# Regrouping the retention score matmuls by head parity, with their decay multiplies and background-queue entries

A Trainium2 kernel in Tile, reviewed for correctness before it was run.

## The reference

~~~python
import jax, jax.numpy as jnp
from jax import lax
import numpy as np
D_MODEL = 1024
BATCH = 1
SEQ = 256
DEPTH = 2
MIX_WIDTH = D_MODEL // 2
RET_HEADS = 4
RET_V_DIM = MIX_WIDTH // RET_HEADS
RET_QK_DIM = RET_V_DIM // 2
RET_CHUNK = 128
SC_WIDTH = MIX_WIDTH
SC_KERNEL = 3
CF_WIDTH = MIX_WIDTH
CF_KERNEL = 31
N_BRANCH = 3
D_FF = int(round(8 * D_MODEL / 3 / 256)) * 256
FFN_KERNEL = 3
ROPE_BASE = 10000.0
EPS = 1e-6
IN_SIZES = [RET_HEADS * RET_QK_DIM, RET_HEADS * RET_QK_DIM, MIX_WIDTH, MIX_WIDTH,
            SC_WIDTH, SC_WIDTH, SC_WIDTH, CF_WIDTH, CF_WIDTH, N_BRANCH * D_MODEL]
IN_WIDTH = sum(IN_SIZES)
kernel_name = "hybrid_retention_shortconv_conformer_gated_block"
def rmsnorm(x, g):
    xf = x.astype(jnp.float32)
    y = xf * lax.rsqrt(jnp.mean(xf * xf, axis=-1, keepdims=True) + EPS)
    return (y * g.astype(jnp.float32)).astype(x.dtype)
def layernorm(x, g, b):
    xf = x.astype(jnp.float32)
    mu = jnp.mean(xf, axis=-1, keepdims=True)
    xc = xf - mu
    y = xc * lax.rsqrt(jnp.mean(xc * xc, axis=-1, keepdims=True) + EPS)
    return (y * g.astype(jnp.float32) + b.astype(jnp.float32)).astype(x.dtype)
def causal_dwconv(x, w, b=None):
    K, C = w.shape
    xp = jnp.pad(x, ((0, 0), (K - 1, 0), (0, 0)))
    y = lax.conv_general_dilated(xp, w.astype(x.dtype)[:, None, :], window_strides=(1,),
                                 padding='VALID', dimension_numbers=('NWC', 'WIO', 'NWC'),
                                 feature_group_count=C)
    if b is not None:
        y = y + b.astype(x.dtype)
    return y
def rotary(x, pos):
    half = x.shape[-1] // 2
    inv = ROPE_BASE ** (-jnp.arange(half, dtype=jnp.float32) / half)
    ang = pos.astype(jnp.float32)[:, None] * inv[None, :]
    cos = jnp.cos(ang)[None, :, None, :]
    sin = jnp.sin(ang)[None, :, None, :]
    x1, x2 = x[..., :half], x[..., half:]
    return jnp.concatenate([x1 * cos - x2 * sin, x2 * cos + x1 * sin], axis=-1)
def retention_chunkwise(q, k, v):
    B, S, H, dk = q.shape
    dv = v.shape[-1]
    C = RET_CHUNK
    N = S // C
    gamma = 1.0 - jnp.exp2(-5.0 - jnp.arange(H, dtype=jnp.float32))
    log_g = jnp.log(gamma)
    i = jnp.arange(C, dtype=jnp.float32)
    diff = i[:, None] - i[None, :]
    decay = jnp.where(diff[None] >= 0,
                      jnp.exp(jnp.maximum(diff, 0.0)[None] * log_g[:, None, None]), 0.0)
    zeta = jnp.exp((C - 1.0 - i)[None, :] * log_g[:, None])
    xi = jnp.exp((i + 1.0)[None, :] * log_g[:, None])
    chunk_decay = jnp.exp(C * log_g)
    def chunks(t):
        return t.reshape(B, N, C, H, t.shape[-1]).transpose(0, 3, 1, 2, 4)
    qc, kc, vc = chunks(q), chunks(k), chunks(v)
    scores = jnp.einsum('bhncd,bhnmd->bhncm', qc, kc) * decay[None, :, None]
    o_inner = jnp.einsum('bhncm,bhnme->bhnce', scores, vc)
    kv = jnp.einsum('bhnmd,bhnme->bhnde', kc * zeta[None, :, None, :, None], vc)
    def step(R, kv_n):
        return chunk_decay[None, :, None, None] * R + kv_n, R
    _, R_prev = lax.scan(step, jnp.zeros((B, H, dk, dv), jnp.float32), jnp.moveaxis(kv, 2, 0))
    R_prev = jnp.moveaxis(R_prev, 0, 2)
    o_cross = jnp.einsum('bhncd,bhnde->bhnce', qc, R_prev) * xi[None, :, None, :, None]
    return (o_inner + o_cross).transpose(0, 2, 3, 1, 4).reshape(B, S, H, dv)
def head_groupnorm(o):
    mu = jnp.mean(o, axis=-1, keepdims=True)
    oc = o - mu
    return oc * lax.rsqrt(jnp.mean(oc * oc, axis=-1, keepdims=True) + EPS)
def setup_inputs(seed: int = 0) -> dict:
    key = jax.random.key(seed)
    ks = jax.random.split(key, 20)
    f32 = jnp.float32
    def w(k, shape, fan_in):
        return jax.random.normal(k, shape, f32) * (fan_in ** -0.5)
    def gain(k, shape):
        return 1.0 + 0.02 * jax.random.normal(k, shape, f32)
    def small(k, shape):
        return 0.01 * jax.random.normal(k, shape, f32)
    L = DEPTH
    return {
        "x": jax.random.normal(ks[0], (BATCH, SEQ, D_MODEL), f32),
        "norm_mix_pre": gain(ks[1], (L, D_MODEL)),
        "norm_mix_post": gain(ks[2], (L, D_MODEL)),
        "norm_ffn_pre": gain(ks[3], (L, D_MODEL)),
        "norm_ffn_post": gain(ks[4], (L, D_MODEL)),
        "w_in": w(ks[5], (L, D_MODEL, IN_WIDTH), D_MODEL),
        "w_ret_out": w(ks[6], (L, MIX_WIDTH, D_MODEL), MIX_WIDTH),
        "sc_conv_w": w(ks[7], (L, SC_KERNEL, SC_WIDTH), SC_KERNEL),
        "w_sc_out": w(ks[8], (L, SC_WIDTH, D_MODEL), SC_WIDTH),
        "cf_conv_w": w(ks[9], (L, CF_KERNEL, CF_WIDTH), CF_KERNEL),
        "cf_conv_b": small(ks[10], (L, CF_WIDTH)),
        "cf_ln_g": gain(ks[11], (L, CF_WIDTH)),
        "cf_ln_b": small(ks[12], (L, CF_WIDTH)),
        "w_cf_out": w(ks[13], (L, CF_WIDTH, D_MODEL), CF_WIDTH),
        "w_o": w(ks[14], (L, D_MODEL, D_MODEL), D_MODEL),
        "w_up": w(ks[15], (L, D_MODEL, 2 * D_FF), D_MODEL),
        "ffn_conv_w": w(ks[16], (L, FFN_KERNEL, 2 * D_FF), FFN_KERNEL),
        "w_down": w(ks[17], (L, D_FF, D_MODEL), D_FF),
    }
def reference(x, norm_mix_pre, norm_mix_post, norm_ffn_pre, norm_ffn_post, w_in, w_ret_out,
              sc_conv_w, w_sc_out, cf_conv_w, cf_conv_b, cf_ln_g, cf_ln_b, w_cf_out, w_o,
              w_up, ffn_conv_w, w_down):
    B, S, D = x.shape
    dt = x.dtype
    pos = jnp.arange(S)
    split_idx = [int(c) for c in np.cumsum(IN_SIZES)[:-1]]
    for l in range(DEPTH):
        h = rmsnorm(x, norm_mix_pre[l])
        proj = h @ w_in[l].astype(dt)
        (q, k, v, g_ret, sc_b, sc_c, sc_x, cf_a, cf_b, gate_logits) = jnp.split(proj, split_idx, axis=-1)
        qh = rotary(q.astype(jnp.float32).reshape(B, S, RET_HEADS, RET_QK_DIM), pos)
        kh = rotary(k.astype(jnp.float32).reshape(B, S, RET_HEADS, RET_QK_DIM), pos) * (RET_QK_DIM ** -0.5)
        vh = v.astype(jnp.float32).reshape(B, S, RET_HEADS, RET_V_DIM)
        o = head_groupnorm(retention_chunkwise(qh, kh, vh)).reshape(B, S, MIX_WIDTH).astype(dt)
        y_ret = (jax.nn.silu(g_ret) * o) @ w_ret_out[l].astype(dt)
        u = causal_dwconv(sc_c * sc_x, sc_conv_w[l])
        y_sc = (sc_b * u) @ w_sc_out[l].astype(dt)
        glu = cf_a * jax.nn.sigmoid(cf_b)
        c = causal_dwconv(glu, cf_conv_w[l], cf_conv_b[l])
        c = jax.nn.silu(layernorm(c, cf_ln_g[l], cf_ln_b[l]))
        y_cf = c @ w_cf_out[l].astype(dt)
        gates = jax.nn.sigmoid(gate_logits).reshape(B, S, N_BRANCH, D)
        merged = gates[:, :, 0] * y_ret + gates[:, :, 1] * y_sc + gates[:, :, 2] * y_cf
        x = x + rmsnorm(merged @ w_o[l].astype(dt), norm_mix_post[l])
        h = rmsnorm(x, norm_ffn_pre[l])
        up = causal_dwconv(h @ w_up[l].astype(dt), ffn_conv_w[l])
        gate, val = jnp.split(up, 2, axis=-1)
        f = (jax.nn.silu(gate) * val) @ w_down[l].astype(dt)
        x = x + rmsnorm(f, norm_ffn_post[l])
    return x
_drawn_inputs = setup_inputs
def setup_inputs(seed=0):
    import zlib
    import numpy as np
    out = dict(_drawn_inputs(seed))
    spreads = {}
    factors = {'norm_ffn_post': 3.177, 'cf_conv_b': 2.687, 'cf_ln_b': 8.0, 'cf_ln_g': 3.803}
    for name, (base, spread) in spreads.items():
        noise = np.random.default_rng([zlib.crc32(name.encode()), seed]).standard_normal(out[name].shape)
        drawn = base * np.exp(spread * noise) if base else spread * noise
        out[name] = __import__('jax').numpy.asarray(drawn.astype(out[name].dtype))
    for name, factor in factors.items():
        out[name] = (out[name] * factor).astype(out[name].dtype)
    return out
~~~

## The kernel before

This version failed with a data race:

~~~text
PsumBankConflict: PSUM bank conflict (core 0): PE WRITE(ac_500) and the earlier PE WRITE(ac_500) both use PSUM bank 7, partitions 0-31, and nothing orders them: the earlier instruction is PE instruction #193 and engine PE is only synchronized with PE instructions through #114. PSUM collision: two Tensor Engine matmuls from different row tiles (stationary operands at SBUF partitions 0 and 64, tiling mode 64x128) write the same PSUM bank quadrant (partitions 0-127 and 0-127) without ordering. The PE array runs different row tiles of one tiling mode concurrently; on trn2 this is NRT error 1004 (PSUM_COLLISION) at 4 or more fp32 columns per matmul and silently wrong sums at 1-2 columns. Order the two with a semaphore wait, or put them on different banks. (neuron-cc's scheduler fences such pairs, in a pass concourse does not run; Tile serializes the accesses to each PSUM bank.)
Prior Instruction I-501 :  PE Matmult wait:S[Activation_49]>=29 out=[dt.float32@ac_500_set:[[512, 128], [1, 256]]] in=[dt.float32@big_188_set:[[1152, 64], [1, 256]], dt.float32@big_188_set+512:[[1152, 64], [1, 128]]] start_tensor_calc=True stop_tensor_calc=True tile_size=(64, 128) tile_position=(0, 0) 
Current Instruction I-502 :  PE Matmult out=[dt.float32@ac_500_set+256:[[512, 128], [1, 256]]] in=[dt.float32@big_188_set+73728:[[1152, 64], [1, 256]], dt.float32@big_188_set+74240:[[1152, 64], [1, 128]]] start_tensor_calc=True stop_tensor_calc=True tile_size=(64, 128) tile_position=(64, 0)  update:S[PE_49]+=2
~~~

~~~python
from contextlib import ExitStack
import numpy as np
import concourse.bass as bass
import concourse.tile as tile
from concourse import mybir
from concourse._compat import with_exitstack
F32 = mybir.dt.float32
F32R = mybir.dt.float32r
AF = mybir.ActivationFunctionType
ALU = mybir.AluOpType
P = 128
D = 1024
S = 256
NT = S // P
L = 2
MW = 512
H = 4
DK = 64
DV = 128
FF = 2816
KC = 31
KS = 3
EPS = 1e-6
NKT = D // P
NFB = FF // P
NPAIR = FF // 256
UNITS = 142
OFF_V, OFF_G = 512, 1024
OFF_SB, OFF_SC, OFF_SX = 1536, 2048, 2560
OFF_A, OFF_B, OFF_GATE = 3072, 3584, 4096
PW_SC = 0
PW_CF = PW_SC + 4 * KS
PW_CB = PW_CF + 4 * KC
PW_LG = PW_CB + 4
PW_LB = PW_LG + 4
PW_FF = PW_LB + 4
PW = PW_FF + 2 * NFB * KS
C_COS = 0
C_SIN = C_COS + NT * 32
C_DEC = C_SIN + NT * 64
C_ID = C_DEC + H * S
CW = C_ID + P
NB = 7
NRAW = 4
LOOK = 5
class Weights:
    def __init__(self, tc, wpool, rpool, w):
        self.tc, self.nc = tc, tc.nc
        self.wpool, self.rpool, self.w = wpool, rpool, w
        self.n = w.shape[0]
        self.raw, self.hi, self.lo = {}, {}, {}
        self.nd = self.np_ = self.cur = 0
        self.live = []
    def _dma(self, upto):
        while self.nd <= min(upto, self.n - 1):
            r = self.rpool.tile([P, 1024], F32, name="raw", tag="raw")
            self.nc.sync.dma_start(out=r, in_=self.w[self.nd])
            self.raw[self.nd] = r
            self.nd += 1
    def pump(self, upto):
        oldest = self.live[0] if self.live else self.cur
        while self.np_ <= min(upto, oldest + NB - 1, self.n - 1):
            i = self.np_
            self._dma(i + NRAW - 1)
            r = self.raw.pop(i)
            hi = self.wpool.tile([P, 1024], F32R, name="whi", tag="whi")
            lo = self.wpool.tile([P, 1024], F32R, name="wlo", tag="wlo")
            self.nc.scalar.activation(out=hi, in_=r, func=AF.Copy)
            self.nc.vector.tensor_tensor(out=lo, in0=r, in1=hi.bitcast(F32), op=ALU.subtract)
            self.hi[i], self.lo[i] = hi, lo
            self.np_ += 1
    def get(self):
        i = self.cur
        self.live.append(i)
        self.cur += 1
        self.pump(i + LOOK)
        return i, self.hi[i], self.lo[i]
    def rel(self, i):
        self.live.remove(i)
        del self.hi[i], self.lo[i]
        self.pump(self.cur - 1 + LOOK)
@with_exitstack
def block_kernel(ctx: ExitStack, tc: tile.TileContext, x, w, gains, par, cst, out):
    nc = tc.nc
    PS = bass.MemoryType.PSUM
    const = ctx.enter_context(tc.tile_pool(name="const", bufs=1))
    rpool = ctx.enter_context(tc.tile_pool(name="rpool", bufs=NRAW))
    wpool = ctx.enter_context(tc.tile_pool(name="wpool", bufs=NB))
    actp = ctx.enter_context(tc.tile_pool(name="actp", bufs=13))
    big = ctx.enter_context(tc.tile_pool(name="big", bufs=9))
    gp = ctx.enter_context(tc.tile_pool(name="gp", bufs=2))
    sp = ctx.enter_context(tc.tile_pool(name="sp", bufs=5))
    tiny = ctx.enter_context(tc.tile_pool(name="tiny", bufs=8))
    mmp = ctx.enter_context(tc.tile_pool(name="mmp", bufs=4, space=PS))
    acp = ctx.enter_context(tc.tile_pool(name="acp", bufs=4, space=PS))
    W = Weights(tc, wpool, rpool, w)
    def act_t():
        return actp.tile([P, 2, 2, S], F32R, name="act", tag="act")
    def big_t(shape):
        n = int(np.prod(shape))
        t = big.tile([P, 1152], F32, name="big", tag="big")
        v = t[:, :n]
        if len(shape) == 2:
            v = v.rearrange("p (a b) -> p a b", b=shape[1])
        return v
    def sm_t():
        return sp.tile([P, 512], F32, name="sm", tag="sm")
    def tn_t(n=2):
        t = tiny.tile([P, 8], F32, name="tn", tag="tn")
        return t[:, :n]
    def mm_t():
        return mmp.tile([P, 512], F32, name="mm", tag="mm")
    def ac_t():
        return acp.tile([P, 512], F32, name="ac", tag="ac")
    def v2(t):
        return t.rearrange("p (a b) -> p a b", b=S)
    def v4(t):
        return t.rearrange("p (a b) -> p a b", b=P)
    def split(src, hi, lo):
        nc.scalar.activation(out=hi, in_=src, func=AF.Copy)
        nc.vector.tensor_tensor(out=lo, in0=src, in1=hi.bitcast(F32), op=ALU.subtract)
    xs = const.tile([P, NT, D], F32, name="xs")
    cs = const.tile([P, CW], F32, name="cs")
    ps_ = const.tile([P, L * PW], F32, name="par")
    mhalf = const.tile([P, 8], F32, name="mhalf")
    ones = const.tile([P, P], F32, name="ones")
    for t in range(NT):
        nc.sync.dma_start(out=xs[:, t, :], in_=x[t * P:(t + 1) * P, :])
    def load_gain(l, k):
        g = gp.tile([P, D], F32, name="gain", tag="gain")
        nc.sync.dma_start(out=g, in_=gains[l, k:k + 1, :].broadcast_to([P, D]))
        return g
    g_pre0 = load_gain(0, 0)
    nc.sync.dma_start(out=cs, in_=cst)
    nc.sync.dma_start(out=ps_, in_=par)
    nc.vector.memset(mhalf, -0.5)
    nc.vector.memset(ones, 1.0 / MW)
    ident = cs[:, C_ID:C_ID + P]
    cos = [cs[:, C_COS + 32 * t:C_COS + 32 * (t + 1)] for t in range(NT)]
    sin = [cs[:, C_SIN + 64 * t:C_SIN + 64 * (t + 1)].rearrange("p (a b) -> p a b", b=32)
           for t in range(NT)]
    dec = cs[:, C_DEC:C_DEC + H * S].rearrange("p (h n) -> p h n", n=S)
    def rsq(ss, n=1):
        r = tn_t(n)
        nc.gpsimd.tensor_tensor(out=r, in0=ss, in1=mhalf[:, :n], op=ALU.pow)
        return r
    def sum_sq(src2):
        ss = tn_t(2)
        for j, s in enumerate(src2):
            junk = sm_t()
            nc.scalar.activation(out=junk, in_=s, func=AF.Square, scale=1.0 / 32.0,
                                 accum_out=ss[:, j:j + 1])
        s1 = tn_t(1)
        nc.vector.tensor_scalar(out=s1, in0=ss[:, 0:1], scalar1=ss[:, 1:2], scalar2=EPS,
                                op0=ALU.add, op1=ALU.add)
        return s1
    def hb(ap, j):
        return ap[:, j * 512:(j + 1) * 512]
    def new_hT():
        return [act_t().rearrange("p k h (t n) -> p t k h n", n=P) if False else
                actp.tile([P, NT, 2, 2, P], F32R, name="act", tag="act") for _ in range(4)]
    def prenorm(t, gain, hT):
        xt = xs[:, t, :]
        xg = big_t([D])
        for j in range(2):
            nc.vector.tensor_tensor(out=hb(xg, j), in0=hb(xt, j), in1=hb(gain, j), op=ALU.mult)
        r = rsq(sum_sq([hb(xt, 0), hb(xt, 1)]))
        diag = sp.tile([P, P], F32, name="diag", tag="diag", bufs=2)
        nc.vector.tensor_scalar(out=diag, in0=ident, scalar1=r, scalar2=None, op0=ALU.mult)
        for b in range(2):
            pt = mm_t()
            for k in range(4):
                nc.tensor.matmul(pt[:, k * P:(k + 1) * P],
                                 xg[:, (4 * b + k) * P:(4 * b + k + 1) * P], diag,
                                 start=True, stop=True)
            pv = v4(pt)
            for q in range(2):
                tl = hT[2 * b + q]
                split(pv[:, 2 * q:2 * q + 2, :], tl[:, t, :, 0, :], tl[:, t, :, 1, :])
    def postnorm(t, acc, gain):
        r_src = sum_sq(acc)
        pg = big_t([D])
        for j in (1, 0):
            nc.vector.tensor_tensor(out=hb(pg, j), in0=acc[j], in1=hb(gain, j), op=ALU.mult)
        r = rsq(r_src)
        for j in range(2):
            nc.vector.scalar_tensor_tensor(out=hb(xs[:, t, :], j), in0=hb(pg, j), scalar=r,
                                           in1=hb(xs[:, t, :], j), op0=ALU.mult, op1=ALU.add)
    def rhs_h(hT, kt, hl):
        return hT[kt // 2][:, :, kt % 2, hl, :]
    def lhs_h(hT, kt, hl, t):
        return hT[kt // 2][:, t, kt % 2, hl, :]
    def ws_block(hT, o):
        i, wh, wl = W.get()
        o = o.rearrange("p (t n) -> p t n", n=P)
        for kt in range(NKT):
            for hl in range(2):
                nc.tensor.matmul(o, wh[:, kt * P:(kt + 1) * P], rhs_h(hT, kt, hl),
                                 start=(kt == 0 and hl == 0), stop=False)
        for kt in range(NKT):
            nc.tensor.matmul(o, wl[:, kt * P:(kt + 1) * P], rhs_h(hT, kt, 0),
                             start=False, stop=(kt == NKT - 1))
        W.rel(i)
    bgq = []
    def bg(budget):
        while bgq and budget > 0:
            c, f = bgq.pop(0)
            f()
            budget -= c
    def ws_pair(hT, budget=0.0):
        pt = mm_t()
        for b in range(2):
            ws_block(hT, pt[:, b * S:(b + 1) * S])
            bg(budget)
        return pt
    def y_pair(mid, budget=0.0):
        pt = mm_t()
        i, wh, wl = W.get()
        for b in range(2):
            o = pt[:, b * S:(b + 1) * S]
            for kt in range(4):
                m = mid[kt // 2]
                s = slice(kt * 256 + b * P, kt * 256 + (b + 1) * P)
                for hl in range(2):
                    nc.tensor.matmul(o, wh[:, s], m[:, kt % 2, hl, :],
                                     start=(kt == 0 and hl == 0), stop=False)
            for kt in range(4):
                m = mid[kt // 2]
                s = slice(kt * 256 + b * P, kt * 256 + (b + 1) * P)
                nc.tensor.matmul(o, wl[:, s], m[:, kt % 2, 0, :], start=False, stop=(kt == 3))
        W.rel(i)
        bg(budget)
        return pt
    def xs_unit(u, hT, acc, t, first, last):
        i, wh, wl = u
        for j in range(2):
            kt = 2 * first_k[i] + j
            s = slice(j * 512, (j + 1) * 512)
            nc.tensor.matmul(acc, lhs_h(hT, kt, 0, t), wh[:, s], start=(first and j == 0), stop=False)
            nc.tensor.matmul(acc, lhs_h(hT, kt, 1, t), wh[:, s], start=False, stop=False)
            nc.tensor.matmul(acc, lhs_h(hT, kt, 0, t), wl[:, s], start=False, stop=(last and j == 1))
    first_k = {}
    def down_unit(u, fl, acc, t, first, last):
        i, wh, wl = u
        lh, ll = fl
        tsl = slice(t * P, (t + 1) * P)
        for j in range(2):
            nc.tensor.matmul(acc[j], lh[:, tsl], hb(wh, j), start=first, stop=False)
        for j in range(2):
            nc.tensor.matmul(acc[j], lh[:, tsl], hb(wl, j), start=False, stop=False)
        for j in range(2):
            nc.tensor.matmul(acc[j], ll[:, tsl], hb(wh, j), start=False, stop=last)
    def layer(l, hT, g_post, nxt):
        pb = l * PW
        def pp(c):
            return ps_[:, pb + c:pb + c + 1]
        v_s = big_t([NT, 512])
        gs = big_t([NT, 512])
        qkT = big_t([4, S])
        def get_xs(k):
            u = W.get()
            first_k[u[0]] = k
            return u
        def rotary(t, ps):
            a = sm_t()
            b = sm_t()
            r = sm_t()
            pv = ps.rearrange("p (h two d) -> p h two d", two=2, d=32)
            bv = b.rearrange("p (h two d) -> p h two d", two=2, d=32)
            nc.vector.tensor_tensor(out=a.rearrange("p (h d) -> p h d", d=32),
                                    in0=ps.rearrange("p (h d) -> p h d", d=32),
                                    in1=cos[t].unsqueeze(1).broadcast_to([P, 16, 32]), op=ALU.mult)
            for z in range(2):
                nc.vector.tensor_tensor(out=bv[:, :, z, :], in0=pv[:, :, 1 - z, :],
                                        in1=sin[t][:, z:z + 1, :].broadcast_to([P, 8, 32]),
                                        op=ALU.mult)
            nc.vector.tensor_tensor(out=r, in0=a, in1=b, op=ALU.add)
            pt = mm_t()
            for k in range(4):
                nc.tensor.transpose(out=pt[:, k * P:(k + 1) * P], in_=r[:, k * P:(k + 1) * P],
                                    identity=ident)
            nc.scalar.activation(out=qkT[:, :, t * P:(t + 1) * P], in_=v4(pt), func=AF.Copy)
        qa = [ac_t(), ac_t()]
        va = [ac_t(), ac_t()]
        uq = [get_xs(k) for k in range(2)]
        for k in range(2):
            xs_unit(uq[k], hT, qa[0], 0, k == 0, False)
        uq += [get_xs(k) for k in range(2, 4)]
        for k in range(2, 4):
            xs_unit(uq[k], hT, qa[0], 0, False, k == 3)
        uv = [get_xs(k) for k in range(2)]
        for k in range(2):
            xs_unit(uv[k], hT, va[0], 0, k == 0, False)
        for k in range(4):
            xs_unit(uq[k], hT, qa[1], 1, k == 0, k == 3)
            W.rel(uq[k][0])
        rotary(0, qa[0])
        for k in range(2):
            xs_unit(uv[k], hT, va[1], 1, k == 0, False)
            W.rel(uv[k][0])
        rotary(1, qa[1])
        for k in range(2, 4):
            u = get_xs(k)
            for t in range(NT):
                xs_unit(u, hT, va[t], t, False, k == 3)
            W.rel(u[0])
        for t in range(NT):
            nc.scalar.activation(out=v_s[:, t, :], in_=va[t], func=AF.Copy)
        ga = [ac_t(), ac_t()]
        for k in range(4):
            u = get_xs(k)
            for t in range(NT):
                xs_unit(u, hT, ga[t], t, k == 0, k == 3)
            W.rel(u[0])
        for t in range(NT):
            sg = sm_t()
            nc.scalar.activation(out=sg, in_=ga[t], func=AF.Sigmoid)
            nc.vector.tensor_tensor(out=gs[:, t, :], in0=ga[t], in1=sg, op=ALU.mult)
        midr = [act_t() for _ in range(2)]
        s0 = big_t([H, S])
        s1 = big_t([H, P])
        def scores0(hh):
            pt = ac_t()
            pv = v2(pt)
            for j in range(2):
                h = 2 * hh + j
                rows = slice(64 * j, 64 * j + 64)
                nc.tensor.matmul(pv[:, j, :], qkT[rows, 2 + hh, 0:P], qkT[rows, hh, :],
                                 start=True, stop=True)
            nc.vector.tensor_tensor(out=s0[:, 2 * hh:2 * hh + 2, :], in0=pv,
                                    in1=dec[:, 2 * hh:2 * hh + 2, :], op=ALU.mult)
        def scores1():
            pt = ac_t()
            pv = v4(pt)
            for h in range(H):
                rows = slice(64 * (h % 2), 64 * (h % 2) + 64)
                nc.tensor.matmul(pv[:, h, :], qkT[rows, 2 + h // 2, P:S], qkT[rows, h // 2, P:S],
                                 start=True, stop=True)
            nc.vector.tensor_tensor(out=s1, in0=pv, in1=dec[:, :, 0:P], op=ALU.mult)
        def ret_out(t):
            pt = ac_t()
            for h in range(H):
                hs = slice(h * P, (h + 1) * P)
                nc.tensor.matmul(pt[:, hs], s0[:, h, t * P:(t + 1) * P], v_s[:, 0, hs],
                                 start=True, stop=(t == 0))
                if t:
                    nc.tensor.matmul(pt[:, hs], s1[:, h, :], v_s[:, 1, hs], start=False, stop=True)
            st = tiny.tile([P, H, 6], F32, name="bst", tag="bst", bufs=2)
            mv = tiny.tile([P, H, 2], F32, name="bmv", tag="bmv", bufs=2)
            for h in range(H):
                nc.vector.bn_stats(out=st[:, h, :], in_=pt[:, h * P:(h + 1) * P])
            for h in range(H):
                nc.vector.bn_aggr(out=mv[:, h, :], in_=st[:, h, :])
            ve = tn_t(4)
            nc.vector.tensor_scalar(out=ve, in0=mv[:, :, 1], scalar1=EPS, scalar2=None, op0=ALU.add)
            r = rsq(ve, 4)
            on = sm_t()
            for h in range(H):
                hs = slice(h * P, (h + 1) * P)
                nc.vector.tensor_scalar(out=on[:, hs], in0=pt[:, hs], scalar1=mv[:, h, 0:1],
                                        scalar2=r[:, h:h + 1], op0=ALU.subtract, op1=ALU.mult)
            mg = sm_t()
            nc.vector.tensor_tensor(out=mg, in0=on, in1=gs[:, t, :], op=ALU.mult)
            return mg
        def ret_tr(t, mg):
            pt = ac_t()
            for k in range(4):
                nc.tensor.transpose(out=pt[:, k * P:(k + 1) * P], in_=mg[:, k * P:(k + 1) * P],
                                    identity=ident)
            pv = v4(pt)
            tsl = slice(t * P, (t + 1) * P)
            for q in range(2):
                split(pv[:, 2 * q:2 * q + 2, :], midr[q][:, :, 0, tsl], midr[q][:, :, 1, tsl])
        gpad = big_t([4, KC - 1 + S])
        nc.gpsimd.memset(gpad[:, :, 0:KC - 1], 0.0)
        mgs = {}
        bgq.append((1.0, lambda: scores0(0)))
        bgq.append((1.0, lambda: scores0(1)))
        bgq.append((1.0, scores1))
        for t in range(NT):
            bgq.append((2.0, lambda t=t: mgs.__setitem__(t, ret_out(t))))
        for t in range(NT):
            bgq.append((1.0, lambda t=t: ret_tr(t, mgs[t])))
        for j in range(2):
            pbk = ws_pair(hT, 1.0)
            sg = sm_t()
            nc.scalar.activation(out=sg, in_=pbk, func=AF.Sigmoid)
            pak = ws_pair(hT, 1.0)
            nc.vector.tensor_tensor(out=gpad[:, 2 * j:2 * j + 2, KC - 1:], in0=v2(pak), in1=v2(sg),
                                    op=ALU.mult)
        cc_t = big_t([4, S])
        def conv_tap(k, b):
            tap = pp(PW_CF + b * KC + k)
            src = gpad[:, b, k:k + S]
            if k == 0:
                nc.vector.tensor_scalar(out=cc_t[:, b, :], in0=src, scalar1=tap,
                                        scalar2=pp(PW_CB + b), op0=ALU.mult, op1=ALU.add)
            else:
                nc.vector.scalar_tensor_tensor(out=cc_t[:, b, :], in0=src, scalar=tap,
                                               in1=cc_t[:, b, :], op0=ALU.mult, op1=ALU.add)
        for k in range(KC):
            for b in range(4):
                bgq.append((0.34, lambda k=k, b=b: conv_tap(k, b)))
        midc = [act_t() for _ in range(2)]
        def ln_mean():
            pm = ac_t()
            for b in range(4):
                nc.tensor.matmul(pm[:, 0:S], ones, cc_t[:, b, :], start=(b == 0), stop=(b == 3))
            nc.vector.tensor_tensor(out=cc_t, in0=cc_t,
                                    in1=pm[:, 0:S].unsqueeze(1).broadcast_to([P, 4, S]),
                                    op=ALU.subtract)
        def ln_var():
            sq = big_t([4, S])
            nc.scalar.activation(out=sq, in_=cc_t, func=AF.Square)
            pv = ac_t()
            for t in range(NT):
                for b in range(4):
                    nc.tensor.matmul(pv[:, 2 * t:2 * t + 1], sq[:, b, t * P:(t + 1) * P],
                                     ones[:, 0:1], start=(b == 0), stop=(b == 3))
            ve = tn_t(2)
            nc.vector.tensor_scalar(out=ve, in0=pv[:, 0:4:2], scalar1=EPS, scalar2=None,
                                    op0=ALU.add)
            r = rsq(ve, 2)
            rb = ac_t()
            dg = sm_t()
            for t in range(NT):
                nc.vector.tensor_scalar(out=dg[:, t * P:(t + 1) * P], in0=ident,
                                        scalar1=r[:, t:t + 1], scalar2=float(MW), op0=ALU.mult,
                                        op1=ALU.mult)
            for t in range(NT):
                nc.tensor.matmul(rb[:, t * P:(t + 1) * P], ones, dg[:, t * P:(t + 1) * P],
                                 start=True, stop=True)
            nc.vector.tensor_tensor(out=cc_t, in0=cc_t,
                                    in1=rb[:, 0:S].unsqueeze(1).broadcast_to([P, 4, S]),
                                    op=ALU.mult)
        def ln_fin(q):
            y = sm_t()
            yv = v2(y)
            for j in range(2):
                b = 2 * q + j
                nc.scalar.activation(out=yv[:, j, :], in_=cc_t[:, b, :], func=AF.Identity,
                                     bias=pp(PW_LB + b), scale=pp(PW_LG + b))
            sg = sm_t()
            nc.scalar.activation(out=sg, in_=y, func=AF.Sigmoid)
            m = sm_t()
            nc.vector.tensor_tensor(out=m, in0=y, in1=sg, op=ALU.mult)
            mv = v2(m)
            split(mv, midc[q][:, :, 0, :], midc[q][:, :, 1, :])
        bgq.append((2.5, ln_mean))
        bgq.append((2.5, ln_var))
        bgq.append((1.2, lambda: ln_fin(0)))
        bgq.append((1.2, lambda: ln_fin(1)))
        zpad = big_t([4, KS - 1 + S])
        nc.gpsimd.memset(zpad[:, :, 0:KS - 1], 0.0)
        u_t = big_t([4, S])
        mids = [act_t() for _ in range(2)]
        for j in range(2):
            pc = ws_pair(hT, 1.0)
            c_s = sm_t()
            nc.scalar.activation(out=c_s, in_=pc, func=AF.Copy)
            px = ws_pair(hT, 1.0)
            nc.vector.tensor_tensor(out=zpad[:, 2 * j:2 * j + 2, KS - 1:], in0=v2(px), in1=v2(c_s),
                                    op=ALU.mult)
            for k in range(KS):
                for b in (2 * j, 2 * j + 1):
                    tap = pp(PW_SC + b * KS + k)
                    src = zpad[:, b, k:k + S]
                    if k == 0:
                        nc.vector.tensor_scalar(out=u_t[:, b, :], in0=src, scalar1=tap,
                                                scalar2=None, op0=ALU.mult)
                    else:
                        nc.vector.scalar_tensor_tensor(out=u_t[:, b, :], in0=src, scalar=tap,
                                                       in1=u_t[:, b, :], op0=ALU.mult,
                                                       op1=ALU.add)
        for j in range(2):
            pbk = ws_pair(hT, 1.0)
            m = sm_t()
            mv = v2(m)
            nc.vector.tensor_tensor(out=mv, in0=v2(pbk), in1=u_t[:, 2 * j:2 * j + 2, :],
                                    op=ALU.mult)
            split(mv, mids[j][:, :, 0, :], mids[j][:, :, 1, :])
        merged = [big_t([4, S]) for _ in range(2)]
        mT = []
        for br, mid in enumerate((midr, mids, midc)):
            for cc in range(4):
                pg = ws_pair(hT, 1.35)
                sg = sm_t()
                nc.scalar.activation(out=sg, in_=pg, func=AF.Sigmoid)
                if br == 2 and cc == 0:
                    bg(1e9)
                py = y_pair(mid, 1.35)
                mg = merged[cc // 2][:, 2 * (cc % 2):2 * (cc % 2) + 2, :]
                if br == 0:
                    nc.vector.tensor_tensor(out=mg, in0=v2(py), in1=v2(sg), op=ALU.mult)
                    continue
                pr = sm_t()
                nc.vector.tensor_tensor(out=pr, in0=py, in1=sg, op=ALU.mult)
                nc.vector.tensor_tensor(out=mg, in0=mg, in1=v2(pr), op=ALU.add)
                if br == 2:
                    m = act_t()
                    split(mg, m[:, :, 0, :], m[:, :, 1, :])
                    mT.append(m)
        g_fpre = load_gain(l, 2)
        acc = [[ac_t(), ac_t()] for _ in range(NT)]
        held = []
        for kt in range(NKT):
            u = W.get()
            fl = (mT[kt // 2][:, kt % 2, 0, :], mT[kt // 2][:, kt % 2, 1, :])
            down_unit(u, fl, acc[0], 0, kt == 0, kt == NKT - 1)
            if kt < 2:
                down_unit(u, fl, acc[1], 1, kt == 0, False)
                W.rel(u[0])
            else:
                held.append((kt, u, fl))
        hT2 = new_hT()
        postnorm(0, acc[0], g_post)
        prenorm(0, g_fpre, hT2)
        for kt, u, fl in held:
            down_unit(u, fl, acc[1], 1, False, kt == NKT - 1)
            W.rel(u[0])
        postnorm(1, acc[1], g_post)
        prenorm(1, g_fpre, hT2)
        g_fpost = load_gain(l, 3)
        acc = [[ac_t(), ac_t()] for _ in range(NT)]
        ft = {}
        def conv3(ps, dst, blk):
            pv, dv = v2(ps), v2(dst)
            for b in range(2):
                nc.scalar.activation(out=dv[:, b, :], in_=pv[:, b, :], func=AF.Identity,
                                     scale=pp(PW_FF + (blk + b) * KS + 2))
            for sh in (1, 2):
                for b in range(2):
                    nc.vector.scalar_tensor_tensor(
                        out=dv[:, b, sh:], in0=pv[:, b, :S - sh],
                        scalar=pp(PW_FF + (blk + b) * KS + 2 - sh), in1=dv[:, b, sh:],
                        op0=ALU.mult, op1=ALU.add)
        def up(i):
            pg = ws_pair(hT2)
            ga = sm_t()
            conv3(pg, ga, 2 * i)
            gsl = sm_t()
            nc.scalar.activation(out=gsl, in_=ga, func=AF.Silu)
            pv = ws_pair(hT2)
            va = sm_t()
            conv3(pv, va, NFB + 2 * i)
            f = sm_t()
            nc.vector.tensor_tensor(out=f, in0=gsl, in1=va, op=ALU.mult)
            m = act_t()
            split(v2(f), m[:, :, 0, :], m[:, :, 1, :])
            ft[i] = m
        def down(i, ts_):
            res = []
            for b in range(2):
                u = W.get()
                fl = (ft[i][:, b, 0, :], ft[i][:, b, 1, :])
                for t in ts_:
                    down_unit(u, fl, acc[t], t, i == 0 and b == 0, i == NPAIR - 1 and b == 1)
                if len(ts_) == NT:
                    W.rel(u[0])
                else:
                    res.append((u, fl, i == NPAIR - 1 and b == 1))
            return res
        DLY = 3
        for i in range(NPAIR):
            up(i)
            if i >= DLY:
                down(i - DLY, (0, 1))
        g_n = load_gain(l + 1, 0) if nxt else None
        held = []
        for i in range(NPAIR - DLY, NPAIR):
            held += down(i, (0,))
        hTn = new_hT() if nxt else None
        postnorm(0, acc[0], g_fpost)
        if nxt:
            prenorm(0, g_n, hTn)
        else:
            nc.sync.dma_start(out=out[0:P, :], in_=xs[:, 0, :])
        for u, fl, last in held:
            down_unit(u, fl, acc[1], 1, False, last)
            W.rel(u[0])
        postnorm(1, acc[1], g_fpost)
        if nxt:
            prenorm(1, g_n, hTn)
        else:
            nc.sync.dma_start(out=out[P:S, :], in_=xs[:, 1, :])
        return hTn
    hT = new_hT()
    W.pump(1)
    for t in range(NT):
        prenorm(t, g_pre0, hT)
    for l in range(L):
        g_post = load_gain(l, 1)
        hT = layer(l, hT, g_post, l + 1 < L)
def _pack_layer(w_in, w_ret, w_sc, w_cf, w_o, w_up, w_down):
    out = []
    win = w_in.reshape(NKT, P, -1)
    wup = w_up.reshape(NKT, P, -1)
    def xs(c0):
        for k in range(4):
            out.append(win[2 * k:2 * k + 2, :, c0:c0 + 512].transpose(1, 0, 2).reshape(P, 1024))
    def ws(src, c0):
        for b in range(2):
            c = c0 + b * P
            out.append(src[:, :, c:c + P].transpose(1, 0, 2).reshape(P, 1024))
    for c in (0, OFF_V, OFF_G):
        xs(c)
    for j in range(2):
        ws(win, OFF_B + 256 * j)
        ws(win, OFF_A + 256 * j)
    for j in range(2):
        ws(win, OFF_SC + 256 * j)
        ws(win, OFF_SX + 256 * j)
    for j in range(2):
        ws(win, OFF_SB + 256 * j)
    for br, wy in enumerate((w_ret, w_sc, w_cf)):
        wy = wy.reshape(4, P, D)
        for cc in range(4):
            ws(win, OFF_GATE + br * D + 256 * cc)
            out.append(wy[:, :, 256 * cc:256 * cc + 256].transpose(1, 0, 2).reshape(P, 1024))
    for kt in range(NKT):
        out.append(w_o[kt * P:(kt + 1) * P])
    def down(i):
        for b in range(2):
            r = (2 * i + b) * P
            out.append(w_down[r:r + P])
    for i in range(NPAIR):
        ws(wup, 256 * i)
        ws(wup, FF + 256 * i)
        if i >= 3:
            down(i - 3)
    for i in range(NPAIR - 3, NPAIR):
        down(i)
    return out
def _chan(a):
    k, c = a.shape
    return a.reshape(k, c // P, P).transpose(2, 1, 0).reshape(P, -1)
def _consts():
    c = np.zeros((P, CW), np.float32)
    inv = (np.float32(10000.0) ** (-np.arange(32, dtype=np.float32) / np.float32(32))).astype(np.float32)
    ang = np.arange(S, dtype=np.float32)[:, None] * inv[None, :]
    co, si = np.cos(ang), np.sin(ang)
    for t in range(NT):
        r = slice(t * P, (t + 1) * P)
        c[:, C_COS + 32 * t:C_COS + 32 * (t + 1)] = co[r]
        c[:, C_SIN + 64 * t:C_SIN + 64 * t + 32] = -si[r]
        c[:, C_SIN + 64 * t + 32:C_SIN + 64 * t + 64] = si[r]
    d = np.arange(S)[None, :] - np.arange(P)[:, None]
    for h in range(H):
        g = 1.0 - 2.0 ** (-5.0 - h)
        c[:, C_DEC + h * S:C_DEC + (h + 1) * S] = np.where(d >= 0, g ** np.maximum(d, 0), 0.0) * DK ** -0.5
    c[:, C_ID:C_ID + P] = np.eye(P)
    return c
def kernel(**inputs):
    import concourse.bacc as bacc
    from concourse.bass_utils import run_bass_kernel_spmd
    a = {k: np.asarray(v) for k, v in inputs.items()}
    units = []
    pars = []
    for l in range(L):
        units += _pack_layer(a["w_in"][l], a["w_ret_out"][l], a["w_sc_out"][l], a["w_cf_out"][l],
                             a["w_o"][l], a["w_up"][l], a["w_down"][l])
        pars += [_chan(a["sc_conv_w"][l]), _chan(a["cf_conv_w"][l]), _chan(a["cf_conv_b"][l][None]),
                 _chan(a["cf_ln_g"][l][None]), _chan(a["cf_ln_b"][l][None]),
                 _chan(a["ffn_conv_w"][l])]
    arrays = {
        "x_dram": np.ascontiguousarray(a["x"].reshape(S, D)),
        "w_dram": np.ascontiguousarray(np.stack(units)),
        "gain_dram": np.ascontiguousarray(np.stack(
            [a["norm_mix_pre"], a["norm_mix_post"], a["norm_ffn_pre"], a["norm_ffn_post"]], axis=1)),
        "par_dram": np.ascontiguousarray(np.concatenate(pars, axis=1)),
        "cst_dram": _consts(),
    }
    nc = bacc.Bacc("TRN2", target_bir_lowering=False, num_devices=1)
    args = [nc.dram_tensor(n, v.shape, F32, kind="ExternalInput").ap() for n, v in arrays.items()]
    o = nc.dram_tensor("out_dram", (S, D), F32, kind="ExternalOutput").ap()
    with tile.TileContext(nc) as tc:
        block_kernel(tc, *args, o)
    r = run_bass_kernel_spmd(nc, [arrays], core_ids=[0])
    return np.asarray(r.results[0]["out_dram"]).reshape(1, S, D)
~~~

## The change

The retention scores are K=64 matmuls, so even heads use SBUF partitions 0-63 of `qkT` and odd heads use 64-127. The change issues the scores by head parity, so that each PSUM tile is filled from a single PE row tile. The decay multiply then scatters each pair of heads into `s0` and `s1` with a stride of two. `scores1` becomes two calls, and the background queue gains one entry.

~~~diff
--- before.py
+++ after.py
@@ -318,26 +318,24 @@
             nc.vector.tensor_tensor(out=gs[:, t, :], in0=ga[t], in1=sg, op=ALU.mult)
         midr = [act_t() for _ in range(2)]
         s0 = big_t([H, S])
         s1 = big_t([H, P])
-        def scores0(hh):
-            pt = ac_t()
-            pv = v2(pt)
+        def scores0(par):
+            rows = slice(64 * par, 64 * par + 64)
+            pv = v2(ac_t())
             for j in range(2):
-                h = 2 * hh + j
-                rows = slice(64 * j, 64 * j + 64)
-                nc.tensor.matmul(pv[:, j, :], qkT[rows, 2 + hh, 0:P], qkT[rows, hh, :],
+                nc.tensor.matmul(pv[:, j, :], qkT[rows, 2 + j, 0:P], qkT[rows, j, :],
                                  start=True, stop=True)
-            nc.vector.tensor_tensor(out=s0[:, 2 * hh:2 * hh + 2, :], in0=pv,
-                                    in1=dec[:, 2 * hh:2 * hh + 2, :], op=ALU.mult)
-        def scores1():
-            pt = ac_t()
-            pv = v4(pt)
-            for h in range(H):
-                rows = slice(64 * (h % 2), 64 * (h % 2) + 64)
-                nc.tensor.matmul(pv[:, h, :], qkT[rows, 2 + h // 2, P:S], qkT[rows, h // 2, P:S],
+            nc.vector.tensor_tensor(out=s0[:, par::2, :], in0=pv, in1=dec[:, par::2, :],
+                                    op=ALU.mult)
+        def scores1(par):
+            rows = slice(64 * par, 64 * par + 64)
+            pv = v4(ac_t())
+            for j in range(2):
+                nc.tensor.matmul(pv[:, j, :], qkT[rows, 2 + j, P:S], qkT[rows, j, P:S],
                                  start=True, stop=True)
-            nc.vector.tensor_tensor(out=s1, in0=pv, in1=dec[:, :, 0:P], op=ALU.mult)
+            nc.vector.tensor_tensor(out=s1[:, par::2, :], in0=pv[:, 0:2, :],
+                                    in1=dec[:, par::2, 0:P], op=ALU.mult)
         def ret_out(t):
             pt = ac_t()
             for h in range(H):
                 hs = slice(h * P, (h + 1) * P)
@@ -375,9 +373,10 @@
         nc.gpsimd.memset(gpad[:, :, 0:KC - 1], 0.0)
         mgs = {}
         bgq.append((1.0, lambda: scores0(0)))
         bgq.append((1.0, lambda: scores0(1)))
-        bgq.append((1.0, scores1))
+        bgq.append((1.0, lambda: scores1(0)))
+        bgq.append((1.0, lambda: scores1(1)))
         for t in range(NT):
             bgq.append((2.0, lambda t=t: mgs.__setitem__(t, ret_out(t))))
         for t in range(NT):
             bgq.append((1.0, lambda t=t: ret_tr(t, mgs[t])))
~~~

## The check

The check is the build for the chip, then a run in the instruction-level simulator with its race detector on. The run must end, and the outputs must be finite and agree with the reference within bounds. The ways it can end:

A. it passes
B. a data race: two accesses to the same memory (SBUF, PSUM or DRAM) that nothing orders, a PSUM bank conflict among them
C. a semaphore race: a wait that different increments can meet, or an increment or clear that is not ordered with a wait and can change what the wait sees
D. deadlock or hang: instructions wait on each other for ever, whether the build finds the cycle, the simulator stops, or the run times out
E. NaN or inf turns up in an output or on the way
F. wrong values: finite, but they differ from the reference by more than the check allows
G. a read of memory that was never written or still holds another tile's data, or an access out of bounds
H. the build refuses the kernel: no space, an operand or instruction that the hardware rules do not allow, or a check of the builder such as low-precision accumulation
I. the chip stops the program with an error

## The review, before the run

**Row tiles and PSUM banks (the old failure).** The old `scores0(hh)` put heads 2hh (rows 0-63) and 2hh+1 (rows 64-127) in one bank, and `scores1` did the same with four heads. Now `rows = slice(64 * par, 64 * par + 64)` is fixed for a whole call, and each call takes its own `ac_t()`. One `ac_t` tile is [128, 512] fp32, which is exactly one 2 KiB bank. Parity 0 and parity 1 may still overlap in the array, but on different banks, which the hardware allows. No other matmul has K below 128: projections, `ret_out`, `ln_mean`, `ln_var` and `down_unit` all contract 128 rows.

**Bank reuse.** The `acp` pool has four slots. A later tile in a slot must wait for the DVE or ACT read of the earlier one, and that read waited for its matmuls. A parity-0 bank that passes to another row tile or to a full-array matmul is therefore ordered through the reader.

**Written bits.** Each score matmul is a complete group with `start=True, stop=True`. The second start clears the bank's bits but not its data, and nothing accumulates afterwards. `prenorm` already packs four such groups in a bank. `scores1` fills only columns 0-255, and the multiply reads only `pv[:, 0:2, :]`, so no unwritten PSUM is read.

**Head indexing.** `rotary` transposes into block 0 = q heads 0,1; block 1 = q heads 2,3; blocks 2 and 3 = k likewise. Head h is block h//2, rows 64*(h%2). With j = h//2 and par = h%2, `qkT[rows, 2 + j, ...]` against `qkT[rows, j, ...]` gives h = 2j+par. `par::2` maps j to par+2j, so parity 1 writes heads 1 and 3. `dec[:, par::2, :]` uses the same index. `ret_out` still reads `s0[:, h, ...]` and `s1[:, h, :]`, all four of which are written.

**Shapes.** The `scores0` operands are [128, 2, 256] and the `scores1` operands are [128, 2, 128]. The open-ended stride `1::2` over four entries must yield two. A stepped slice already exists in `pv[:, 0:4:2]`, though with an even start. This is the only new builder form.

**Name shadowing.** `par` hides the DRAM argument only inside the two helpers. `dma_start(out=ps_, in_=par)` is outside them.

**Background queue.** There are now 4 score items, 2 `ret_out` and 2 `ret_tr`, so 8. The GLU loop makes 2 × 2 × 2 = 8 calls of `bg(1.0)`, each taking one item. The queue is empty before the 124 conv taps are appended, so the later order is the same as before. Taps: 12 calls × 3 = 36, then 12 × 4 = 48 in branch 0, then 40 in branch 1. The norm steps follow, and `bg(1e9)` drains anything left before `midc` is used.

**Slots.** In the shifted order `sm` holds at most the first `sg`, `on0`, `mg0`, `on1`, `mg1`. `on0` is freed once `mg0` is written, so the next `sg` gets a slot. `mm` and `ac` tiles are freed by their readers. `big` order is unchanged, and `W.get` order is untouched because background items take no weights.

**Code after the old stopping point.** The 142 units match the consumption order. The decay g^(n-m)/8 covers the inner and cross terms. `rb` gives r because the 1/512 in `ones` cancels `float(MW)`. `conv3` shifts and taps agree with the causal convolution. The w_o and FFN accumulators each own a bank, so the late `down_unit` calls add to intact partial sums. Pad columns are memset. Every base of the power is a mean square or variance plus EPS, so no NaN arises. The hi/lo float32r products drop only lo×lo.

**Least trusted place.** The strided `s0[:, par::2, :]` and `s1[:, par::2, :]` writes come first. After them comes the later half of the kernel, which the old run never reached (the `Silu` activation, the one-column matmuls in `ln_var`). Neither shows an error on reading.

Chances: A 85%, B 4%, C 1%, D 2%, E 1%, F 3%, G 1%, H 2%, I 1%.

Forecast: A

## The result

The version passed the check.

## Why

**The old failure is counted down to one pair.** The message shows two PE matmuls writing `ac_500` at column 0 and column 256. Their operands start at `big_188_set` and at `+73728`. A row of that tile is 1152 elements, so 73728 is 64 × 1152, which is partition 64. The stationary offset of 512 is block 2 of `qkT`. Those are the `j = 0` and `j = 1` matmuls of the old `scores0(0)`: heads 0 and 1, different row tiles, one bank, no wait on the second. The old run stopped there.

**Why the new grouping holds.** In the new helpers `rows = slice(64 * par, 64 * par + 64)` is fixed before the loop over `j`. Each call takes one `ac_t()`, a [128, 512] fp32 tile that fills exactly one bank. Both matmuls of a call therefore use the same row tile. Nothing in the code makes one parity wait for the other, but they write different tiles, and the pool has four slots. The Trainium skill's page on PSUM puts the collision between row tiles at one bank and quadrant, and the tool message gives a semaphore wait or different banks as the way out.

**Bank reuse.** Per layer the four score calls take four `ac` tiles, and `ret_out(0)` takes the fifth. That tile can have a slot only after its earlier user's reader is done. For score tiles this is the decay multiply on DVE, which itself waits for both matmuls. This orders row-tile writes before later full-array writes in the same bank.

**`scores1` needed the split too.** The old form put `rows = slice(64 * (h % 2), 64 * (h % 2) + 64)` for h = 0 to 3 into one bank. By the same rule it would have conflicted. That is an inference; the old run did not reach it.

**Indices.** Head h lies in block h // 2 at rows 64 × (h % 2). With j = h // 2, the head is 2j + par. `s0[:, par::2, :]` and `dec[:, par::2, :]` step through exactly those heads. Keeping the old `2 * hh:2 * hh + 2` slices with `par` in place of `hh` would have stored heads 0 and 2 as heads 0 and 1, with head 1's decay on head 2: finite, wrong values (not run).

**The half-filled bank.** `scores1` now writes 2 × 128 columns of a 512-column tile. The multiply reads `pv[:, 0:2, :]`, so it stays inside what was written. A read of blocks 2 and 3 would have met data not written by this call (not run).

**Several starts in one bank.** Each matmul has `start=True, stop=True`. The second start clears written bits but no data, and no later matmul accumulates onto these scores.

**The queue.** It now holds 4 + 2 + 2 = 8 items. The GLU loop makes 2 × 2 × 2 = 8 `bg` calls with budget 1.0, and each takes one item because every cost is at least 1.0. The queue is empty when the conv taps are appended. `lambda: scores1(0)` and `lambda: scores1(1)` hold literals, so no loop variable is captured late.

**What the evidence does not settle.** Two runs are shown: the old form fails, the new form passes. No run has only `scores0` regrouped, or the old order with an added wait. The pass covers the whole kernel, so the code after the old stopping point is confirmed only as part of the total. The margin of the numerical agreement is not printed.

## On a chip

The simulator's pass does not show that parity-0 and parity-1 score matmuls, which may overlap in the PE array, run clean on silicon. The Trainium skill's page on PSUM ties the error to a shared bank and quadrant, and the code gives the two parities separate banks; no chip run is shown. The accuracy of the float32r products and of the activation tables on a chip is likewise not shown.

## The review in hindsight

The review was right. The deciding step was "`rows = slice(64 * par, 64 * par + 64)` is fixed for a whole call, and each call takes its own `ac_t()`", joined to the check that no other matmul in the kernel contracts fewer than 128 rows. Together with the paragraph on bank reuse they show that the one kind of pair the old message names can no longer write one bank without ordering.

It also followed the regrouping to its second consequence: storing by parity moves heads, so it checked h = 2j + par against `s0`, `s1` and `dec`, and that `ret_out` still finds all four heads. The count of eight queue items against eight `bg` calls closed the scheduling question.

It could have tied the old message to code by the offsets 73728 = 64 × 1152 and 512, which would have proved that the reported pair was `scores0(0)`. It relied on the row slices alone, which was enough for the forecast.

## What to carry to other kernels

When matmuls with K of 64 or less start at different SBUF partitions, check that those of different row tiles of one tiling mode do not write one PSUM bank and quadrant without ordering, even in disjoint columns; program order on the PE is not enough. Look for every loop with the same pattern, not only the one that the message names. When the cure is to regroup by start partition, follow the new order through every index that stores, scales and later reads the result, and check that a bank now only partly filled is read only where it was written.
